# A change to a kernel

A Trainium2 kernel in raw Bass. Each change is traced through the code before it is run; then its result is given, and at the end why.

## The inputs

From the reference program:

~~~python
D_MODEL = 1024
BATCH = 1
SEQ = 256
DEPTH = 2
GDN_HEADS = D_MODEL // 256
GDN_DK = 128
GDN_DV = 128
GDN_CONV = 4
GDN_CHUNK = 64
MOBA_HEADS = D_MODEL // 128
MOBA_DH = 64
MOBA_BLOCK = 256
MOBA_TOPK = 3
MOBA_QCHUNK = 32
ROPE_DIMS = MOBA_DH // 4
ROPE_THETA = 500000.0
GDN_QK_W = GDN_HEADS * GDN_DK
GDN_V_W = GDN_HEADS * GDN_DV
MOBA_W = MOBA_HEADS * MOBA_DH
D_MIX = GDN_V_W + MOBA_W
IN_SPLITS = (GDN_QK_W, GDN_QK_W, GDN_V_W, GDN_HEADS, GDN_HEADS, GDN_V_W, MOBA_W, MOBA_W, MOBA_W)
N_IN = sum(IN_SPLITS)
D_FF = 256 * ((8 * D_MODEL // 3 + 255) // 256)
FFN_CONV = 3
DEEPNORM_ALPHA = (2 * DEPTH) ** 0.25
DEEPNORM_BETA = (8 * DEPTH) ** -0.25
LN_EPS = 1e-5
NORM_EPS = 1e-6
DEPTH_2 = 1
HEAD_DIM = 64
N_DIFF_HEADS = D_MODEL // 2 // (2 * HEAD_DIM)
DIFF_WIDTH = N_DIFF_HEADS * 2 * HEAD_DIM
N_DIL_HEADS = D_MODEL // 2 // HEAD_DIM
DIL_WIDTH = N_DIL_HEADS * HEAD_DIM
MIX_WIDTH = DIFF_WIDTH + DIL_WIDTH
DIL_PATTERNS = ((128, 1), (512, 4), (2048, 16))
def setup_inputs(seed=0):
    out = dict(first_inputs(seed))
    for name, value in second_inputs(seed + 1).items():
        if name != "x":
            out[name + "_2"] = value
    return out
def setup_inputs(seed=0):
    import zlib
    import numpy as np
    out = dict(_drawn_inputs(seed))
    spreads = {}
    factors = {'gdn_norm_g': 5.669,
     'ffn_conv_b': 5.227,
     'norm1_g_2': 2.776,
     'lam_q2_2': 5.885,
     'lam_k2_2': 4.862,
     'subln_g_2': 4.244,
     'norm2_g_2': 3.745,
     'norm_f_g_2': 2.871}
    for name, (base, spread) in spreads.items():
        noise = np.random.default_rng([zlib.crc32(name.encode()), seed]).standard_normal(out[name].shape)
        drawn = base * np.exp(spread * noise) if base else spread * noise
        out[name] = __import__('jax').numpy.asarray(drawn.astype(out[name].dtype))
    for name, factor in factors.items():
        out[name] = (out[name] * factor).astype(out[name].dtype)
    return out
~~~

## The kernel

This version passes the check below. Parts that the changes do not touch are left out, as marked.

~~~python
import numpy as np
from contextlib import ExitStack
import concourse.bass as bass
from concourse import mybir
F32 = mybir.dt.float32
U32 = mybir.dt.uint32
ACT = mybir.ActivationFunctionType
ALU = mybir.AluOpType
AX = mybir.AxisListType
P = 128
S = 256
T = S // P
D = 1024
KT = D // P
DEPTH = 2
H = 4
DK = 128
CHUNK = 64
FF = 2816
# ... lines 20 to 23 left out
BUCKETS, BIAS_HEADS = 32, 12
# ... lines 25 to 31 left out
OFF = {"q": 0, "k": 512, "v": 1024, "ab": 1536, "z": 1544, "qb": 2056, "kb": 2568, "vb": 3080}
# ... lines 33 to 37 left out
CHUNKS, PAIRS = S // CHUNK, H // 2
# ... lines 39 to 43 left out
PAIR_AT = [(u, kk, n) for u, n in enumerate(DOWN_PAIRS) for kk in range(n)]
# ... lines 45 to 49 left out
GU_RING = 4
HALF = FF // 2
HT = HALF // P
PIECES = [(0, 512), (512, 512), (1024, 384)]
DOWN_CHUNKS = [(1024, 3), (0, 2), (256, 2), (512, 2), (768, 2)]
D_RING, DOWNS = len(DOWN_CHUNKS), 2 * len(DOWN_CHUNKS)
UP_BANKS = (0, 1, 4, 5)
# ... lines 57 to 62 stand in the diff
H2_BANKS = (0, 1, 4, 5)
HID_BANKS, OUT_BANK = (3, 4, 6), (4, 0)
def constants():
    i = np.arange(P)[:, None]
# ... lines 67 to 70 left out
    parts = {
        "ident": (i == j) * 1.0,
# ... lines 73 to 75 left out
        "half": same * 1.0,
# ... lines 77 to 83 left out
    for m in range(2 * H):
# ... lines 85 to 105 left out
def bias_tables():
    rel = np.arange(-(S - 1), S + 1)
    n = np.abs(rel)
    half, exact = BUCKETS // 2, BUCKETS // 4
# ... lines 110 to 132 left out
def build(nc, a, out, scratch, CAT):
    ctx = ExitStack()
    with ctx:
        free = SBUF_FLOATS
        arena = ctx.enter_context(nc.sbuf_tensor("arena", [P, free], F32))
        banks = ctx.enter_context(nc.psum_tensor("bank", [P, 8 * 512], F32))
        ps = [banks[:, 512 * i:512 * i + 512] for i in range(8)]
        sems = {}
        def sem(name):
            if name not in sems:
                sems[name] = ctx.enter_context(nc.semaphore(name))
            return sems[name]
# ... lines 145 to 149 left out
            def take(self, *dims):
                n = int(np.prod(dims))
                assert self.at + n <= self.hi, (dims, self.at, n, self.hi)
                v = arena[:, self.at:self.at + n]
                self.at += n
                if len(dims) == 2:
                    v = v.rearrange("p (x y) -> p x y", y=dims[1])
                if len(dims) == 3:
                    v = v.rearrange("p (x y z) -> p x y z", y=dims[1], z=dims[2])
                if len(dims) == 4:
                    v = v.rearrange("p (x y z w) -> p x y z w", y=dims[1], z=dims[2], w=dims[3])
                return v
# ... lines 162 to 165 left out
        ident, ones = table("ident"), table("ones")
        ln_eps, norm_eps, subln_eps = (table("eps")[:, i:i + 1] for i in range(3))
        x = keep.take(T, D)
        xT = keep.take(KT, S)
# ... lines 170 to 178 left out
        gate_up_ring = Region(ring_at, free).take(GU_RING, 2, FF)
# ... lines 180 to 187 left out
        ln_g, ln_b = layer_scratch.take(D), layer_scratch.take(D)
# ... lines 189 to 227 left out
        low_sums, middle_sums, high_sums = (Region(lo, hi) for lo, hi in ((feed_forward.at, second_small_at),
                                            (second_small_at + P + 4 * DH + 8, after_experts_ring), (after_experts_ring + D + 320 + D, a_end)))
        weight_sums = [r.take(3, 512) for r in (middle_sums,) * 3 + (high_sums,) * 2]
        hidden_sums = [r.take(3, P) for r in (low_sums,) * 3 + (middle_sums,) * 2]
        shared_sum = high_sums.take(512)
        second_scratch = Region(after_experts_ring, free)
        gain = second_scratch.take(D)
        c_tiny = second_scratch.take(320)
# ... lines 236 to 243 stand in the diff
        va, vd = second_attention.take(T, 512), second_attention.take(T, 512)
        scores_2 = second_attention.take(4, 2, S)
        probs_t_2 = second_attention.take(2, 4, S)
        diff_out = second_attention.take(T, 512)
        bias_scratch = Region(a_end, free)
        distance_bias, bucket_table, bucket_bias = bias_scratch.take(2 * S), bias_scratch.take(2 * S), bias_scratch.take(BIAS_HEADS)
        mix_flat = mixT.rearrange("p x y -> p (x y)")
        expert_gate = mix_flat[:, 0:HALF]
        ahead_gate = expert_gate, const[:, CAT["cum"][0]:CAT["cum"][0] + HALF]
# ... lines 253 to 258 stand in the diff
        second_tiny_at = [0]
        def second_tiny(*dims):
            n = int(np.prod(dims))
            v = c_tiny[:, second_tiny_at[0]:second_tiny_at[0] + n]
            second_tiny_at[0] += n
# ... lines 264 to 276 left out
        routing = xT.rearrange("p x y -> p (x y)")[0:NE, 1280:2048].rearrange("p (x y) -> p x y", y=S)
# ... lines 278 to 280 left out
        def _(sp):
            sp.dma_start(x[:, 0, :], a["x"][0, 0:P, :]).then_inc(sem("x_in0"), 16)
            sp.sem_inc(sem("rows_used"), ROW_UNITS)
# ... lines 284 to 295 left out
            def stream(l, u, halves, before=None):
                name, value = before or (used(l, u - RING) if u >= RING else used(l - 1, UNITS + u - RING))
                sp.wait_ge(sem(name), value)
                for to_, from_ in halves:
                    sp.dma_start(to_, from_).then_inc(sem(f"slot_in{u % RING}"), 16)
# ... lines 301 to 311 left out
            for l in range(DEPTH):
                name, value = used(l - 1, UNITS - RING)
                sp.wait_ge(sem(name), value)
                for j in range(2):
                    w_ = a["w_in"][bass.ds(l, 1), :, OFF["k"] + 256 * j:OFF["k"] + 256 * j + 256].rearrange("o (k p) n -> p (o k) n", p=P)
                    sp.dma_start(slot(0, 512)[:, :, 256 * j:256 * j + 256], w_).then_inc(sem("first_columns" if j == 0 else "slot_in0"), 16)
                for u in (2, 1) + tuple(range(3, len(UNITS_IN))):
                    name = UNITS_IN[u]
                    stream(l, u, columns(a["w_in"], l, OFF[name], AB_COLUMNS if name == "ab" else 512, u))
                    if u == RING - 1:
                        sp.wait_ge(sem("x_rows"), at(l, "x_rows", 2))
                        c = a["gdn_conv_w"][bass.ds(l, 1)].rearrange("o j (t p) -> (o j t) p", p=P)
                        sp.dma_start(conv_rows[0:48, 0, :], c).then_inc(sem("conv_in"), 16)
                        f = a["ffn_conv_w"][bass.ds(l, 1)].rearrange("o j (t p) -> (o j t) p", p=P)
                        sp.dma_start(conv_rows[0:88, 1, :], f[0:88, :]).then_inc(sem("conv_in"), 16)
                        sp.dma_start(conv_rows[0:44, 2, :], f[88:132, :]).then_inc(sem("conv_in"), 8 * 2)
                        sp.dma_start(conv_rows[44:88, 2, :], a["ffn_conv_b"][bass.ds(l, 1)].rearrange("o (t p) -> (o t) p", p=P)).then_inc(sem("conv_in"), 16)
                        for i in range(2):
                            for to_, name_ in ((dt_bias, "gdn_dt_bias"), (a_log, "gdn_a_log")):
                                sp.dma_start(to_[CHUNK * i:CHUNK * i + CHUNK, :], a[name_][bass.ds(l, 1), i, :].broadcast_to([CHUNK, PAIRS])).then_inc(sem("small_in"), 16)
                        sp.dma_start(norm_gain, a["gdn_norm_g"][bass.ds(l, 1), :].rearrange("o p -> p o")).then_inc(sem("small_in"), 16)
                        sp.dma_start(ln_g, bcast(a["ln1_g"], l, D)).then_inc(sem("ln1_in"), 16)
                        sp.dma_start(ln_b, bcast(a["ln1_b"], l, D)).then_inc(sem("ln1_in"), 16)
                for i in range(2):
                    stream(l, U_OUT + i, rows(a["w_out"], l, 4 * i, 4, U_OUT + i))
                for i in range(11):
# ... lines 338 to 342 left out
                    if i == RING - 1:
                        sp.wait_ge(sem("x_rows"), at(l, "x_rows", 4))
                        sp.dma_start(ln_g, bcast(a["ln2_g"], l, D)).then_inc(sem("ln2_in"), 16)
                        sp.dma_start(ln_b, bcast(a["ln2_b"], l, D)).then_inc(sem("ln2_in"), 16)
                k0 = 0
                for i, n in enumerate(DOWN_PAIRS):
# ... lines 349 to 352 left out
            for u, c in enumerate(UNITS_IN_2):
                stream(DEPTH, u, columns(a["w_in_2"], 0, c, 512, u), ("projected_2", 2 * (u - RING + 1)) if u >= RING else None)
            sp.sem_inc(sem("gate_up_free"), GU_RING)
            sp.sem_inc(sem("down_free"), D_RING)
            def gate_up(e, k, slot_, ahead=0):
                to_ = gate_up_extra if slot_ == EXTRA else gate_up_ring[:, slot_]
                for n, w in enumerate(("w_gate_2", "w_up_2")):
                    sp.dma_start(to_[:, n, :], a[w][0, ahead:][bass.ds(e, 1), k * P:(k + 1) * P, :].rearrange("o p n -> (o p) n")
                                 ).then_inc(sem(f"gu_in{slot_}"), 16)
            def down(e, j, ahead=0):
                b = j % D_RING
                c0, r = DOWN_CHUNKS[b]
                lo = j // D_RING * HALF + c0
                sp.dma_start(down_ring[b].rearrange("p r n -> p (r n)"), a["w_down_2"][0, ahead:][bass.ds(e, 1), lo:lo + r * P, :].rearrange("o (p r) n -> (o p) (r n)", p=P)
# ... lines 367 to 372 stand in the diff
            for k in (0, D_RING - 1):
                down(0, k)
            sp.wait_ge(sem("projected_2"), 12)
# ... lines 376 to 381 stand in the diff
            down(0, 1)
            sp.wait_ge(sem("rows_used"), (DEPTH + 1) * ROW_UNITS + 2)
            gate_up(0, 2, 2)
# ... lines 385 to 390 stand in the diff
                    gate_up(e, k, (k + GU_RING - 1) % GU_RING, ahead)
            def stream_down(e, ks, ahead=0):
                for k in ks:
                    sp.wait_ge(sem("down_free"), e * DOWNS + (ahead * DOWNS + k + 1))
                    down(e, k, ahead)
            for k in range(GU_RING + 1, KT):
                sp.wait_ge(sem("gate_up_free"), k)
# ... lines 398 to 409 stand in the diff
            with sp.Fori(1, NE - 2) as e:
                stream_gate_up(e, range(1, KT), 1)
                stream_down(e, range(D_RING), 1)
                stream_gate_up(e, range(1), 2)
                stream_down(e, range(D_RING, DOWNS), 1)
            stream_gate_up(NE - 1, range(1, KT))
            stream_down(NE - 1, range(DOWNS))
            for t in range(T):
                for h in range(2):
                    cs = slice(h * 512, (h + 1) * 512)
                    sp.wait_ge(sem("final_rows"), 2 * t + h + 1)
                    sp.dma_start(out[0, t * P:(t + 1) * P, cs], x[:, t, cs]).then_inc(sem("stored"), 16)
            sp.wait_ge(sem("stored"), 32 * T)
        @block.gpsimd
        def _(pool):
# ... lines 425 to 432 left out
            for l in range(DEPTH):
# ... lines 434 to 439 left out
                if l == 0:
                    pool.wait_ge(sem("bias_out"), 16)
                    for n in range(4):
                        pool.wait_ge(sem("up_product"), 4 + 3 * n)
                        hs = slice(3 * n, 3 * n + 3)
                        pool.dma_start(scratch[hs, 2 * S:].rearrange("h (p n) -> h p n", p=P), scratch[hs, 0:2 * S].unsqueeze(1).broadcast_to([3, P, 2 * S])).then_inc(sem("bias_out"), 16)
            pool.wait_ge(sem("rows_used"), DEPTH * ROW_UNITS + 1)
            pool.dma_start(gain, a["norm1_g_2"].broadcast_to([P, D])).then_inc(sem("gain_in1"), 16)
# ... lines 448 to 450 left out
            for h in range(H):
                pool.dma_start(bias_diff[:, h, :], bias_of(h)).then_inc(sem("bias_back"), 16)
            pool.dma_start(subln_gain, a["subln_g_2"].broadcast_to([P, P])).then_inc(sem("second_small_in"), 16)
            for n, name in enumerate(("lam_q1_2", "lam_k1_2", "lam_q2_2", "lam_k2_2")):
# ... lines 455 to 458 left out
            for h in range(2 * H):
                pool.dma_start(bias_dil[:, h, :], bias_of(H + h)).then_inc(sem("bias_back"), 16)
            pool.wait_ge(sem("h1_rows"), T)
            pool.dma_start(gain, a["norm2_g_2"].broadcast_to([P, D])).then_inc(sem("gain_in2"), 16)
            pool.wait_ge(sem("h2_rows"), T)
            pool.dma_start(gain, a["norm_f_g_2"].broadcast_to([P, D])).then_inc(sem("gain_in3"), 16)
        LAYER_PAIRS = [("causal", n) for n in range(4)]
        SECOND_PAIRS = [("diff", n) for n in range(4)] + [("dil", n) for n in range(4)]
# ... lines 467 to 484 left out
        def _(pe):
            mm, tr = nc.tensor.matmul, nc.tensor.transpose
# ... lines 487 to 502 left out
            def channels(u, j0, bank, t=None, step=1, half=None):
                w = slot(u, 512)
                lo, n = (0, S) if t is None else (t * P, P)
# ... lines 506 to 515 left out
            def down_product(l, between, between_pair):
                def product(m, i):
# ... lines 518 to 530 left out
                    return mm(ps[PRODUCT_BANK[m]][:, :], left, right, start=(i == 0), stop=(i == KP - 1))
# ... lines 532 to 557 left out
                for m in LAST_ORDER:
                    for i in range(STREAMED_PAIRS, KP):
                        if m == 1:
                            raw_ready(i)
                        elif m == 6:
# ... lines 563 to 565 left out
                        last = product(m, i)
                        if m == 7 and unit_ends(i):
                            last.then_inc(sem("rows_used"), 1)
                    if m != 7:
                        last.then_inc(sem("product_done"), 1)
                if between_pair is None:
                    between()
            def attention(l, pairs, at_step={}):
                n = 2 * len(pairs)
                for i in range(n + 4):
                    if i < n:
                        kind, pr = pairs[i // 2]
                        q, k, _, E, PT = attention_operands(kind)
                        banks, before = score_banks(kind, i), i - (2 if kind == "causal" else 1)
                        if before >= 0:
                            pe.wait_ge(sem("scores_biased"), at(l, "scores_biased", before + 1))
                        n_ = keys(kind, i % 2)
                        for m in range(2):
                            last = mm(ps[banks[m]][:, 0:n_], q[64 * m:64 * m + 64, pr, (i % 2) * P:(i % 2 + 1) * P],
                                      k[64 * m:64 * m + 64, pr, 0:n_], start=True, stop=True)
                        last.then_inc(sem("scores"), 1)
                    if i in at_step:
                        at_step[i]()
                    if 2 <= i < n + 2:
                        b = i - 2
                        kind, pr = pairs[b // 2]
# ... lines 592 to 596 left out
                        for m in range(1 if kind == "diff" else 2):
                            for kt in range(keys(kind, b % 2) // P):
                                last = tr(ps[transposed_bank(kind, b)][:, (2 * m + kt) * P:(2 * m + kt + 1) * P], E[:, b % 4, m, kt * P:(kt + 1) * P], ident)
                        last.then_inc(sem("probs_transposed"), 1)
                    if i >= 5 and i % 2 == 1:
                        pi = (i - 5) // 2
                        kind, pr = pairs[pi]
                        _, _, v, _, PT = attention_operands(kind)
                        pe.wait_ge(sem("probs_copied"), at(l, "probs_copied", 2 * pi + 2))
                        apart = 1 if kind == "causal" else 2
                        if pi >= apart:
                            pe.wait_ge(*out_read(l, pairs, pi - apart))
                        bank = ps[attended_bank(kind, pi)]
                        if kind == "diff":
                            for t in range(T):
                                for kt in range(T):
                                    last = mm(bank[:, t * P:(t + 1) * P], PT[:, pi % 2, kt, t * P:(t + 1) * P],
                                              v[:, kt, pr * P:(pr + 1) * P], start=(kt == 0), stop=(kt == T - 1))
                        else:
                            for m in range(2):
                                for kt in range(T):
                                    q0 = kt * P if kind == "causal" else 0
                                    last = mm(bank[64 * m:64 * m + 64, q0:S], v[:, kt, (2 * pr + m) * DH:(2 * pr + m + 1) * DH],
                                              PT[:, pi % 2, 2 * m + kt, q0:S], start=(kt == 0), stop=(kt == T - 1))
                        last.then_inc(sem("attended"), 1)
            pe.wait_ge(sem("ident_in"), 16)
            def first_tile(rows):
                pe.wait_ge(sem("x_rows"), rows)
                transpose_x(x, 0, "x0_transposed")
            first_tile(1)
            for l in range(DEPTH):
                def dense(i, quarter):
# ... lines 629 to 636 left out
                    if i >= 12:
                        ks = range(2 * quarter, 2 * quarter + 2)
                        for k in ks:
                            last = mm(ps[bank][:, :], xT[:, k, j0 * P:(j0 + 1) * P], slot(u, 512)[:, k, :], start=(k == 0), stop=(k == KT - 1))
                    else:
                        j, c = quarter // 2, (j0 + quarter // 2) * P
                        ks = range(4 * (quarter % 2), 4 * (quarter % 2) + 4)
                        for k in ks:
                            last = mm(ps[bank][:, j * S:(j + 1) * S], slot(u, 512)[:, k, c:c + P], xT[:, k, :], start=(k == 0), stop=(k == KT - 1))
# ... lines 646 to 656 left out
                HALVES = [slice(CHUNK * i, CHUNK * i + CHUNK) for i in range(2)]
# ... lines 658 to 663 left out
                if l == 0:
                    pe.wait_ge(sem("bias_in"), 48)
                    mm(ps[3][0:BIAS_HEADS, :], bucket_bias[0:BUCKETS + 1, :], bucket_table[0:BUCKETS + 1, :], start=True, stop=True).then_inc(sem("bias_product"), 1)
# ... lines 667 to 674 left out
                tr(ps[2][:, 0:48], conv_rows[0:48, 0, :], ident[0:48, 0:48]).then_inc(sem("conv_transposed"), 1)
# ... lines 676 to 704 left out
                mm(ps[3][:, 40:56], ones, g_by_head.rearrange("p x y -> p (x y)"), start=True, stop=True).then_inc(sem("cumulated"), 1)
# ... lines 706 to 714 left out
                def blocks(t):
# ... lines 716 to 816 left out
                def mix_half(n):
                    m, half = n // 2, n % 2
# ... lines 819 to 882 left out
            L = DEPTH
            pe.wait_ge(sem("x0_copied"), at(L, "x0_copied", 1))
            for n in range(AHEAD):
                if n % 2 == 0:
                    unit_in(L, n // 2)
# ... lines 888 to 891 left out
            pe.wait_ge(sem("x1_copied"), at(L, "x1_copied", 2))
# ... lines 893 to 895 left out
            def second_piece(p):
# ... lines 897 to 899 left out
                if quarter == 0:
                    if i == 0:
                        unit_in(L, u)
                    pe.wait_ge(sem("projected_2_read"), n - 1)
                if u in (2, 5):
                    for k in range(2 * quarter, 2 * quarter + 2):
                        last = mm(bank[:, :], xT[:, k, i * P:(i + 1) * P], slot(u, 512)[:, k, :], start=(k == 0), stop=(k == KT - 1))
                else:
                    j, c = quarter // 2, (2 * i + quarter // 2) * P
                    for k in range(4 * (quarter % 2), 4 * (quarter % 2) + 4):
                        last = mm(bank[:, j * S:(j + 1) * S], slot(u, 512)[:, k, c:c + P], xT[:, k, :], start=(k == 0), stop=(k == KT - 1))
                if quarter == 3:
                    last.then_inc(sem("projected_2"), 1)
            def diff_rows_transposed(t):
                pe.wait_ge(sem("projected_2_read"), 11 + t)
                pe.wait_ge(sem("diff_rows"), t + 1)
                for h in range(H):
                    last = tr(ps[4 + t][:, h * P:(h + 1) * P], diff_out[:, t, h * P:(h + 1) * P], ident)
                last.then_inc(sem("diff_transposed"), 1)
            def diff_mix_half(q):
                m, half = q // 2, q % 2
                t, nh = m // 2, m % 2
                if q == 0:
                    unit_in(L, 6)
                if q in (0, 2):
                    pe.wait_ge(sem("diff_mixed"), m + 1)
                if half == 0 and m >= 2:
                    pe.wait_ge(sem("partial_added"), at(L, "partial_added", m - 1))
                for k in range(2 * half, 2 * half + 2):
                    last = mm(ps[4 + m % 2][:, :], mixT[:, k, t * P:(t + 1) * P], slot(6, 1024)[:, k, nh * 512:(nh + 1) * 512], start=(k == 0), stop=(k == 3))
                if half:
                    last.then_inc(sem("mix_partial"), 1)
            def second_fill(i):
                for p in SECOND_FILL.get(i, ()):
                    second_piece(p)
                if i in (3, 4, 7, 11, 13):
                    pe.wait_ge(sem("projected_2_read"), {3: 4, 4: 6, 7: 9, 11: 10, 13: 12}[i])
                if i in (15, 16):
                    diff_rows_transposed(i - 15)
                if i >= 16:
                    diff_mix_half(2 * (i - 16))
                    diff_mix_half(2 * (i - 16) + 1)
            pe.wait_ge(sem("projected_2_read"), 3)
            attention(L, SECOND_PAIRS, {i: lambda i=i: second_fill(i) for i in range(20)})
            def rows_transposed(t):
                pe.wait_ge(sem("second_rows"), t + 1)
                for kh in range(2):
                    for k in range(4):
                        last = tr(ps[H2_BANKS[2 * t + kh]][:, k * P:(k + 1) * P], x[:, t, (4 * kh + k) * P:(4 * kh + k + 1) * P], ident)
                    last.then_inc(sem("h2_transposed"), 1)
            def logits(t, ks):
                if ks[0] == 0:
                    pe.wait_ge(sem("h2_copied"), 2 * t + 2)
                for k in ks:
                    last = mm(ps[2 + t][:, 0:NE], xT[:, k, t * P:(t + 1) * P], router_w[:, k, :], start=(k == 0), stop=(k == KT - 1))
                if ks[-1] == KT - 1:
# ... lines 956 to 962 stand in the diff
                    if t == 0:
                        pe.wait_ge(sem("attended_read"), at(L, "attended_read", k + 1))
                    elif k == 1:
                        rows_transposed(0)
                    for nh in range(2):
                        last = mm(ps[ROWS_BANKS[2 * t + nh]][:, :], mixT[:, 4 + k, t * P:(t + 1) * P], slot(7, 1024)[:, k, nh * 512:(nh + 1) * 512], start=(k == 0), stop=(k == 3))
                last.then_inc(sem("rows_used" if t else "rows_t0"), 2 if t else 1)
            logits(0, range(6))
            rows_transposed(1)
            logits(0, range(6, KT))
            logits(1, range(KT))
            keep_clock(1)
            for t in range(T):
                pe.wait_ge(sem("affinities"), t + 1)
                tr(ps[6 + t][0:NE, t * P:(t + 1) * P], router[:, t, 0:NE], ident).then_inc(sem("affinities_transposed"), 1)
            keep_clock(4)
            def token_columns(tokens, ready, bank, done):
                pe.wait_ge(sem(ready), 1)
                for t in range(T):
                    last = tr(ps[bank][:, NE * t:NE * t + NE], tokens[:, t * P:(t + 1) * P], ident[0:NE, 0:NE])
# ... lines 983 to 987 left out
            def rows_gathered(done):
                for t in range(T):
                    pe.wait_ge(sem("one_hot"), T * done - T + t + 1)
                    for q in range(4):
                        last = mm(ps[7][32 * q:32 * q + 32, 0:256], one_hot[:, t, 32 * q:32 * q + 32], normed_rows[:, t, 256 * q:256 * q + 256], start=(t == 0), stop=(t == T - 1))
                last.then_inc(sem("rows_gathered"), 1)
                pe.wait_ge(sem("pair_ready"), done)
                for t in range(T):
                    last = mm(ps[2][:, 400:402], one_hot[:, t, :], chosen_pair[:, t, :], start=(t == 0), stop=(t == T - 1))
                last.then_inc(sem("places_found"), 1)
            def gathered_transposed(done):
                pe.wait_ge(sem("gathered_copied"), done)
                for h in range(2):
                    last = tr(ps[7][:, 256 + h * P:256 + (h + 1) * P], gathered[:, h * P:(h + 1) * P], ident)
# ... lines 1002 to 1005 left out
            def keep_clock_on_rows():
                mm(ps[1][:, :], ident, normed_rows[:, 0, 0:512], start=True, stop=True)
            def expert(e, first=False):
                pe.wait_ge(sem("expert_tokens"), e + 1)
                if not first:
                    pe.wait_ge(sem("expert_added"), e * T)
                for k in range(KT):
                    if first and k == EXTRA:
                        s_, weights = EXTRA, gate_up_extra
                        pe.wait_ge(sem(f"gu_in{EXTRA}"), 32)
                    elif first:
                        n = k if k < EXTRA else k - 1
                        s_, weights = n % GU_RING, gate_up_ring[:, n % GU_RING]
                        pe.wait_ge(sem(f"gu_in{s_}"), 32 * (n // GU_RING + 1))
                    else:
                        n = k + GU_RING - 1
# ... lines 1022 to 1034 stand in the diff
                    pe.wait_ge(sem("expert_hidden"), e * 3 + b + 1)
                    for m in (2 * b, 2 * b + 1):
# ... lines 1037 to 1043 stand in the diff
                    if j > D_RING + 1:
                        keep_clock_on_rows()
                    pe.wait_ge(sem(f"d_in{b}"), e * 32 + 16 * (half + 1))
                    for r in range(n):
                        for q in range(4):
                            last = mm(ps[5][32 * q:32 * q + 32, 0:256], hidden_t[:, c0 // P + r, 32 * half:32 * half + 32], down_ring[b][:, r, 256 * q:256 * q + 256],
                                      start=(j == 0 and r == 0), stop=(j == DOWNS - 1 and r == n - 1))
                    last.then_inc(sem("down_free"), 1)
                    if j == D_RING - 1:
                        rows_gathered(e + 2)
                    if j == D_RING:
# ... lines 1055 to 1057 left out
                for t in range(T):
                    for q in range(4):
                        rows = slice(32 * q, 32 * q + 32)
                        last = mm(ps[OUT_BANK[t] + q][:, 0:256], placing[rows, t * P:(t + 1) * P], out_quarters[rows, :], start=True, stop=True)
# ... lines 1062 to 1064 left out
                expert(e)
        @block.scalar
        def _(act):
            f = nc.scalar.activation
            def copy_x1T(l, n):
                act.wait_ge(sem("x1_transposed"), at(l, "x1_transposed", 2 * n + 2))
                f(xT[:, 4:8, P:2 * P], ps[7][:, :].rearrange("p (x y) -> p x y", y=P), ACT.Copy).then_inc(sem("x1_copied"), 1)
            def attention(l, pairs, at_step={}):
                n = 2 * len(pairs)
                for i in range(n + 5):
                    if i < n:
                        E = attention_operands(pairs[i // 2][0])[3]
                        act.wait_ge(sem("scores_biased"), at(l, "scores_biased", i + 1))
                        n_ = keys(pairs[i // 2][0], i % 2)
                        for m in range(2):
                            last = f(E[:, i % 4, m, 0:n_], E[:, i % 4, m, 0:n_], ACT.Exp, bias=neg_max[:, i % 4, m:m + 1], accum_out=exp_sum[:, i % 4, m:m + 1])
                        last.then_inc(sem("exps"), 1)
                    if i in at_step:
                        at_step[i]()
                    if 2 <= i < n + 2:
                        b = i - 2
                        kind, pr = pairs[b // 2]
                        PT = attention_operands(kind)[4]
                        act.wait_ge(sem("probs_transposed"), at(l, "probs_transposed", b + 1))
                        if b // 2 >= 2:
                            act.wait_ge(sem("attended"), at(l, "attended", b // 2 - 1))
                        w = 2 if kind == "diff" else 4
                        kts = T * P // keys(kind, b % 2)
                        f(PT[:, b // 2 % 2, 0:w:kts, (b % 2) * P:(b % 2 + 1) * P],
                          ps[transposed_bank(kind, b)][:, 0:w * P].rearrange("p (x y) -> p x y", y=P)[:, ::kts, :], ACT.Copy).then_inc(sem("probs_copied"), 1)
                    if i >= 6 and i % 2 == 0:
                        pi = (i - 6) // 2
                        kind, pr = pairs[pi]
                        if kind != "diff":
                            act.wait_ge(sem("attended"), at(l, "attended", pi + 1))
                            f(mixT[:, 4 + pr, :], ps[attended_bank(kind, pi)][:, 0:S], ACT.Copy).then_inc(sem("attended_read"), 1)
            act.dma_start(const[:, 0:2 * P + 4], a["consts"][:, 0:2 * P + 4]).then_inc(sem("ident_in"), 16)
            for l in range(DEPTH):
# ... lines 1103 to 1176 left out
                for half in range(2):
                    act.wait_ge(sem("kv_rows"), at(l, "kv_rows", 3 + half))
# ... lines 1179 to 1228 left out
                if l == DEPTH - 1:
                    act.wait_ge(sem("x_rows"), at(l, "x_rows", 5))
                    f(mix_flat[:, 0:D], x[:, 0, :], ACT.Square, accum_out=sum_sq[:, 0:1])
                    act.drain()
                    f(inv_rms[:, 0:1], sum_sq[:, 0:1], ACT.Sqrt, scale=1.0 / D, bias=norm_eps).then_inc(sem("first_rms_root"), 1)
                layer_norm_root(1, 1)
            L = DEPTH
            def rms(n, t):
                if n == 0:
                    act.wait_ge(sem("x_rows"), at(L, "x_rows", t + 1))
                elif n == 1:
# ... lines 1240 to 1243 left out
                if n == 1:
                    act.wait_ge(sem("h2_transposed"), 2 * t + 1)
                    f(xT[:, 0:4, t * P:(t + 1) * P], ps[H2_BANKS[2 * t]][:, :].rearrange("p (x y) -> p x y", y=P), ACT.Copy).then_inc(sem("h2_copied"), 1)
                act.drain()
                f(inv_rms[:, t:t + 1], sum_sq[:, t:t + 1], ACT.Sqrt, scale=1.0 / D, bias=norm_eps).then_inc(sem("rms_root"), 1 if n else 2)
            rms(0, 1)
            copy_x1T(L, 0)
# ... lines 1251 to 1260 left out
            def diff_squares(pi):
                act.wait_ge(sem("diff_read"), pi + 1)
                for t in range(T):
                    f(qaT[:, pi, t * P:(t + 1) * P], diff_out[:, t, pi * P:(pi + 1) * P], ACT.Square, accum_out=lambda_parts[:, 4 * t + pi:4 * t + pi + 1])
            def diff_roots():
                diff_squares(H - 1)
                act.drain()
                f(lambda_parts, lambda_parts, ACT.Sqrt, scale=1.0 / P, bias=subln_eps).then_inc(sem("diff_root"), 1)
            def diff_mixed(t):
                act.wait_ge(sem("diff_transposed"), t + 1)
                f(mixT[:, 0:4, t * P:(t + 1) * P], ps[4 + t][:, :].rearrange("p (x y) -> p x y", y=P), ACT.Copy).then_inc(sem("diff_mixed"), 1)
            attention(L, SECOND_PAIRS, {i: lambda n=n: copy_projected(n) for i, n in SECOND_READS.items()}
                      | {i: lambda pi=pi: diff_squares(pi) for pi, i in enumerate((8, 9, 11))} | {13: diff_roots, 15: lambda: diff_mixed(0), 16: lambda: diff_mixed(1)})
            def copy_gathered(done):
                act.wait_ge(sem("rows_gathered"), done)
                f(gathered, ps[7][:, 0:256], ACT.Copy).then_inc(sem("gathered_copied"), 1)
            for t in range(T):
                rms(1, t)
            for t in range(T):
                act.wait_ge(sem("router_bias"), t + 1)
                f(router[:, t, 0:NE], ps[2 + t][:, 0:NE], ACT.Exp, scale=inv_rms[:, t:t + 1], bias=rmax[:, t:t + 1], accum_out=rsum[:, t:t + 1]).then_inc(sem("router_exps"), 1)
            copy_gathered(1)
            with act.Fori(0, NE) as e:
                for b, (c0, n) in enumerate(PIECES):
                    act.wait_ge(sem("gate_up_free"), GU_RING + e * KT + KT)
                    f(expert_gate[0:64, c0:c0 + n], ps[b][0:64, 0:n], ACT.Silu).then_inc(sem("expert_silu"), 1)
                for b, (c0, n) in enumerate(PIECES):
# ... lines 1288 to 1291 left out
                act.wait_ge(sem("down_free"), e * DOWNS + DOWNS + D_RING)
# ... lines 1293 to 1297 left out
        def _(v):
            w = nc.vector
            def attention(l, pairs, at_step={}):
                n = 2 * len(pairs)
                for i in range(n + 5):
                    if i in at_step:
                        at_step[i]()
                    if i < n:
                        kind, pr = pairs[i // 2]
                        E, t = attention_operands(kind)[3], i % 2
                        v.wait_ge(sem("scores"), at(l, "scores", i + 1))
                        if i >= 4:
                            v.wait_ge(sem("probs_transposed"), at(l, "probs_transposed", i - 3))
                        n_ = keys(kind, t)
                        for m in range(2):
                            if kind == "causal":
                                bias = table("causal")
                            else:
                                bias = bias_diff[:, pr, :] if kind == "diff" else bias_dil[:, 2 * pr + m, :]
                            w.scalar_tensor_tensor(E[:, i % 4, m, 0:n_], ps[score_banks(kind, i)[m]][:, 0:n_], DH ** -0.5, bias[:, P - P * t:P - P * t + n_], ALU.mult, ALU.add)
                        v.drain()
                        w.tensor_reduce(neg_max[:, i % 4, :], E[:, i % 4, :, 0:n_], AX.X, ALU.max, negate=True).then_inc(sem("scores_biased"), 1)
                    if 1 <= i <= n:
                        b = i - 1
                        kind, pr = pairs[b // 2]
                        E = attention_operands(kind)[3]
                        v.wait_ge(sem("exps"), at(l, "exps", b + 1))
                        w.reciprocal(inv_sum[:, b % 4, :], exp_sum[:, b % 4, :])
                        v.drain()
                        if kind == "diff":
                            w.tensor_scalar(inv_sum[:, b % 4, 1:2], inv_sum[:, b % 4, 1:2], neg_lambda, None, ALU.mult)
                            v.drain()
                            w.tensor_scalar(E[:, b % 4, 1, :], E[:, b % 4, 1, :], inv_sum[:, b % 4, 1:2], None, ALU.mult)
                            v.drain()
                            w.scalar_tensor_tensor(E[:, b % 4, 0, :], E[:, b % 4, 0, :], inv_sum[:, b % 4, 0:1], E[:, b % 4, 1, :], ALU.mult, ALU.add).then_inc(sem("probs"), 1)
                        else:
                            n_ = keys(kind, b % 2)
                            for m in range(2):
                                last = w.tensor_scalar(E[:, b % 4, m, 0:n_], E[:, b % 4, m, 0:n_], inv_sum[:, b % 4, m:m + 1], None, ALU.mult)
                            last.then_inc(sem("probs"), 1)
                    if i >= 6 and i % 2 == 0:
                        pi = (i - 6) // 2
                        kind, pr = pairs[pi]
                        if kind == "diff":
                            v.wait_ge(sem("attended"), at(l, "attended", pi + 1))
                            w.tensor_copy(diff_out[:, :, pr * P:(pr + 1) * P], ps[attended_bank(kind, pi)][:, 0:S].rearrange("p (t n) -> p t n", n=P)).then_inc(sem("diff_read"), 1)
# ... lines 1344 to 1350 left out
            def copy_x1T(l, n):
                v.wait_ge(sem("x1_transposed"), at(l, "x1_transposed", 2 * n + 1))
                w.tensor_copy(xT[:, 0:4, P:2 * P], ps[6][:, :].rearrange("p (x y) -> p x y", y=P)).then_inc(sem("x1_copied"), 1)
# ... lines 1354 to 1432 left out
            for l in range(DEPTH):
# ... lines 1434 to 1504 left out
                def half(y, t):
                    return y[:, 4 * t:4 * t + 4, :]
                def level(lv, t):
                    w.tensor_mul(half(level_part, t), half(A_all, t), for_blocks(f"level{lv}", 4)).then_inc(sem("level_masked"), 1)
# ... lines 1509 to 1516 left out
                for t in range(2):
                    w.tensor_sub(half(inverse, t), for_blocks("ident64", 4), half(level_part, t))
                    v.wait_ge(sem("x_product"), at(l, "x_product", t + 1))
                    w.tensor_sub(half(inverse_t, t), for_blocks("ident64", 4), in_blocks(4 + t, 0, 4)).then_inc(sem("inverse_updated"), 1)
# ... lines 1521 to 1601 left out
                def down_sums(i):
                    u, kk, n = PAIR_AT[i]
                    if kk == 0:
                        r, k = (U_DOWN + u) % RING, (U_DOWN + u) // RING
                        first = 16 if r == 0 else 0
                        v.wait_ge(sem(f"slot_in{r}"), l * (UNITS // RING * 32 - first) + 32 * (k + 1) - first)
# ... lines 1608 to 1645 left out
            def rms(n, t, dst, done):
# ... lines 1647 to 1652 left out
                for h in range(parts):
                    cs = slice(h * D // parts, (h + 1) * D // parts)
                    w.scalar_tensor_tensor(dst[:, t, cs], x[:, t, cs], inv_rms[:, t:t + 1], gain[:, cs], ALU.mult, ALU.mult).then_inc(sem(done), 1)
            L = DEPTH
# ... lines 1657 to 1675 left out
            v.wait_ge(sem("bias_back"), 16 * H)
# ... lines 1677 to 1686 left out
            def diff_partial(m):
                v.wait_ge(sem("mix_partial"), at(L, "mix_partial", m + 1))
                xs = x[:, m // 2, (m % 2) * 512:(m % 2 + 1) * 512]
                w.tensor_add(xs, xs, ps[4 + m % 2][:, :]).then_inc(sem("partial_added"), 1)
            attention(L, SECOND_PAIRS, {8: lambda: v.wait_ge(sem("bias_back"), 16 * BIAS_HEADS), 15: diff_scaled, 17: lambda: diff_partial(0), 18: lambda: diff_partial(1),
                                        19: lambda: diff_partial(2), 20: lambda: diff_partial(3)})
            v.drain()
            def second_rows(t):
                if t == 0:
                    v.wait_ge(sem("rows_t0"), at(L, "rows_t0", 1))
# ... lines 1697 to 1703 left out
                w.tensor_copy(xT[:, 4:8, t * P:(t + 1) * P], ps[H2_BANKS[2 * t + 1]][:, :].rearrange("p (x y) -> p x y", y=P)).then_inc(sem("h2_copied"), 1)
# ... lines 1705 to 1707 left out
            def router_bias(t):
                v.wait_ge(sem("logits"), t + 1)
# ... lines 1710 to 1759 left out
            def expert(e):
# ... lines 1761 to 1763 left out
                for b, (c0, n) in enumerate(PIECES):
                    v.wait_ge(sem("expert_silu"), e * 3 + b + 1)
                    for odd in range(2):
                        m = 2 if odd == 0 or b < 2 else 1
                        if b < 2:
                            blocks = lambda y: y.rearrange("p (s n r) -> p r s n", n=P, r=2)[:, odd, :, :]
                        else:
                            blocks = lambda y: y.rearrange("p (n r) -> p r n", r=3)[:, odd::2, :]
# ... lines 1772 to 1774 left out
                v.wait_ge(sem("down_free"), e * DOWNS + DOWNS + D_RING)
# ... lines 1776 to 1808 left out
~~~

## The check

Each version is built for the chip and then run in the instruction-level simulator with its race detector on. The run must end, and the outputs must be finite and agree with the reference within bounds. A version can fail by a data race, a semaphore race, a deadlock, NaN or inf, wrong values, a read of memory that it has not written, or a refusal by the build. The simulator fills memory that was never written with NaN and refuses most reads of bytes that still belong to an earlier tile.

## Change 1, to the kernel above

~~~diff
--- before.py
+++ after.py
@@ -57,6 +57,8 @@
 SECOND_BANKS = (0, 1, 4, 5, 4, 5, 4, 5, 4, 5, 4, 5)
 SECOND_FILL = {**{i: range(3 * i, 3 * i + 3) for i in range(8)}, 8: (24,), 9: (25,), 10: (26, 27), 11: (28, 29), 12: (30, 31)}
 SECOND_READS = {1: 4, 2: 5, 3: 6, 5: 7, 6: 8, 7: 9, 10: 10, 12: 11}
+FIRST_ORDER = (1, 2, 0, 3, 4)
+FIRST_LAST = max(DOWNS // 2 + FIRST_ORDER.index(b) for b in range(3)) + 1
 AHEAD = 3
 EXTRA = GU_RING
 ROWS_BANKS = (2, 3, 6, 7)
@@ -236,8 +238,9 @@
         bias_dil = Region(second_scratch.at, free).take(2 * H, 3 * P)
         normed_rows = second_scratch.take(T, D)
         out_quarters = second_scratch.take(D // 4)
-        second_scratch.take(2 * H * 3 * P - T * D - D // 4)
+        after_quarters = second_scratch.take(2 * H * 3 * P - T * D - D // 4)
         gate_up_extra = second_scratch.take(2, FF)
+        after_extra = second_scratch.take(512)
         bias_diff = Region(CAT["cum"][0], CAT["tok_row"][0]).take(H, 3 * P)
         second_attention = Region(after_ring, after_experts_ring)
         qaT, kaT, qdT, kdT = (second_attention.take(4, S) for _ in range(4))
@@ -253,6 +256,8 @@
         expert_x = xT.rearrange("p x y -> p (x y)")[:, 0:KT * CAP].rearrange("p (k s) -> p k s", s=CAP)
         placing = xT.rearrange("p x y -> p (x y)")[:, 256:512]
         hidden_t = xT.rearrange("p x y -> p (x y)")[:, 512:512 + (HT + 1) * 64].rearrange("p (k s) -> p k s", s=64)
+        hidden_flat = xT.rearrange("p x y -> p (x y)")[:, 512:1024]
+        ahead_up = {(0, 0): hidden_flat, (0, 1): after_extra, (2, 0): after_quarters[:, 0:384], (2, 1): after_quarters[:, 384:768]}
         hidden = xT.rearrange("p x y -> p (x y)")[:, 1280:1280 + 6 * P].rearrange("p (m n) -> p m n", n=P)
         gathered = mix_flat[:, HALF:HALF + 256]
         one_hot = mix_flat[:, HALF + 256:HALF + 512].rearrange("p (t n) -> p t n", n=P)
@@ -367,6 +372,10 @@
                              ).then_inc(sem(f"d_in{b}"), 16)
             def gate_ahead(half):
                 sp.dma_start(ahead_gate[half], a["w_gate_2"][0, 0, (EXTRA + 1) * P:(EXTRA + 2) * P, half * HALF:half * HALF + HALF]).then_inc(sem("gate_ahead_in"), 16)
+            def up_ahead(b, half):
+                c0, n = PIECES[b]
+                lo = half * HALF + c0
+                sp.dma_start(ahead_up[b, half], a["w_up_2"][0, 0, (EXTRA + 1) * P:(EXTRA + 2) * P, lo:lo + n]).then_inc(sem("gate_ahead_in"), 16)
             gate_up(0, 4, EXTRA)
             for i in range(2):
                 stream(DEPTH, 6 + i, rows(a["w_out_2"], 0, 4 * i, 4, 6 + i), ("projected_2", 2 * (3 + i)))
@@ -376,6 +385,9 @@
             gate_up(0, 0, 0)
             sp.wait_ge(sem("scores_biased"), at(DEPTH, "scores_biased", 2 * H))
             gate_ahead(1)
+            up_ahead(2, 0)
+            up_ahead(2, 1)
+            up_ahead(0, 1)
             sp.wait_ge(sem("attended"), at(DEPTH, "attended", 8))
             gate_up(0, 1, 1)
             gate_up(0, 3, 3)
@@ -385,6 +397,8 @@
             for k in range(2, D_RING - 1):
                 down(0, k)
             gate_ahead(0)
+            sp.wait_ge(sem("logits"), T)
+            up_ahead(0, 0)
             def stream_gate_up(e, ks, ahead=0):
                 for k in ks:
                     sp.wait_ge(sem("gate_up_free"), e * KT + (ahead * KT + k + 1))
@@ -398,12 +412,15 @@
                 if k > EXTRA + 1:
                     gate_up(0, k, (k - 1) % GU_RING)
                     continue
-                for half in range(2):
-                    cs = slice(half * HALF, half * HALF + HALF)
-                    sp.dma_start(gate_up_ring[:, 0, 1, cs], a["w_up_2"][0, 0, k * P:(k + 1) * P, cs]).then_inc(sem("gu_in0"), 16)
+                c0, n = PIECES[1]
+                w_ = a["w_up_2"][0, 0, k * P:(k + 1) * P, :].rearrange("p (h n) -> p h n", n=HALF)[:, :, c0:c0 + n]
+                sp.dma_start(gate_up_ring[:, 0, 1, :].rearrange("p (h n) -> p h n", n=HALF)[:, :, c0:c0 + n], w_).then_inc(sem("gu_in0"), 32)
             stream_gate_up(1, range(0, 2))
-            stream_down(0, range(D_RING, DOWNS))
+            for i, b in enumerate(FIRST_ORDER):
+                sp.wait_ge(sem("down_free"), D_RING + i + 1)
+                down(0, D_RING + b)
             stream_gate_up(1, range(2, KT))
+            sp.wait_ge(sem("down_free"), D_RING + FIRST_LAST)
             stream_down(1, range(D_RING))
             stream_gate_up(2, range(1))
             stream_down(1, range(D_RING, DOWNS))
@@ -956,7 +973,7 @@
                     last.then_inc(sem("logits"), 1)
             def keep_clock(n, blocks=4):
                 for _ in range(n):
-                    mm(ps[0][:, 0:blocks * P], ident, xT[:, 0:blocks, 0:P], start=True, stop=True)
+                    mm(ps[0][:, 0:blocks * P], ident, x[:, 0, 0:blocks * P], start=True, stop=True)
             unit_in(L, 7)
             for t in range(T):
                 for k in range(4):
@@ -1022,13 +1039,15 @@
                         s_, weights = n % GU_RING, gate_up_ring[:, n % GU_RING]
                         pe.wait_ge(sem(f"gu_in{s_}"), e * (KT // GU_RING * 32) + 32 * (n // GU_RING))
                     if first and k == EXTRA + 1:
-                        pe.wait_ge(sem("gate_ahead_in"), 32)
+                        pe.wait_ge(sem("gate_ahead_in"), 6 * 16)
                     for b, (c0, n) in enumerate(PIECES):
                         for q in range(4):
                             c = (q % 2) * HALF + c0
                             w = weights[:, q // 2, c:c + n]
                             if first and k == EXTRA + 1 and q < 2:
                                 w = ahead_gate[q][:, c0:c0 + n]
+                            elif first and k == EXTRA + 1 and b != 1:
+                                w = ahead_up[b, q % 2]
                             last = mm(ps[b][32 * q:32 * q + 32, 0:n], expert_x[:, k, :], w, start=(k == 0), stop=(k == KT - 1))
                     last.then_inc(sem("gate_up_free"), 1)
                 for b, (c0, n) in enumerate(PIECES):
@@ -1037,7 +1056,7 @@
                         last = tr(ps[HID_BANKS[b]][:, (m % 2) * P:(m % 2 + 1) * P], hidden[:, m, :], ident)
                     last.then_inc(sem("expert_hidden_transposed"), 1)
                 for j in range(DOWNS):
-                    half, b = j // D_RING, j % D_RING
+                    half, b = j // D_RING, FIRST_ORDER[j % D_RING] if first else j % D_RING
                     c0, n = DOWN_CHUNKS[b]
                     if half == 0:
                         pe.wait_ge(sem("expert_hidden_copied"), e * 3 + c0 // 512 + 1)
~~~

### Trace

1. The diff, hunk by hunk.
- Constants: `FIRST_ORDER = (1, 2, 0, 3, 4)`. `FIRST_LAST` = 5 + max(2, 0, 1) + 1 = 8.
- Allocation: the gap after `out_quarters` is named `after_quarters`; `after_extra` takes 512 new floats.
- `hidden_flat` = flat xT[512:1024]; `ahead_up` maps four pieces to buffers.
- `up_ahead(b, half)`: a DMA of `w_up_2` k-tile 5 that adds 16 to `gate_ahead_in`.
- Three `up_ahead` calls after `gate_ahead(1)`; `up_ahead(0, 0)` after a wait on `logits`.
- k = 5: two DMAs of 16 become one DMA of 32 on `gu_in0`, piece 1 only.
- The second-half down loads of expert 0 follow `FIRST_ORDER`; one new `down_free` wait.
- `keep_clock` reads `x` instead of `xT`.
- PE waits for `gate_ahead_in` ≥ 96, reads `ahead_up`, and takes expert 0's down chunks in `FIRST_ORDER`.

2. Layout in `second_scratch`, in floats from the start of `bias_dil`. `bias_dil = Region(second_scratch.at, free).take(2 * H, 3 * P)` spans 8·384 = 3072 floats and does not advance `second_scratch`.
- `normed_rows`: 0..2048.
- `out_quarters`: 2048..2304.
- `after_quarters`: 3072 − 2048 − 256 = 768 floats, 2304..3072.
- `gate_up_extra` starts at 3072, and `after_extra` follows it.

Head h of `bias_dil` spans 384h..384h+384. Head 6 is 2304..2688 and head 7 is 2688..3072. So `ahead_up[2, 0]` is exactly `bias_dil[:, 6, :]` and `ahead_up[2, 1]` is exactly `bias_dil[:, 7, :]`. `after_extra` lies outside the alias. `SBUF_FLOATS` is in lines left out, so the space total cannot be formed.

3. When are heads 6 and 7 read? `SECOND_PAIRS` is four "diff" pairs, then four "dil" pairs, n = 16. At step i VectorE takes `kind, pr = pairs[i // 2]` and `bias = ... bias_dil[:, 2 * pr + m, :]`.
- i = 0..7: "diff", reading `bias_diff`; these give `scores_biased` counts 1..8.
- i = 8, 9: pr = 0, heads 0 and 1.
- i = 14, 15: pr = 3, heads 6 and 7; counts 15 and 16.

Heads 6 and 7 are live until count 16.

4. What guards the new DMAs? The line before them is `sp.wait_ge(sem("scores_biased"), at(DEPTH, "scores_biased", 2 * H))`, count 8. It serves `gate_ahead(1)`, whose target `const[:, CAT["cum"][0]:...]` overlays `bias_diff`, last read at i = 7. Then come `up_ahead(2, 0)` and `up_ahead(2, 1)` with no wait between. The earlier SP waits are `projected_2` ≥ 12 and smaller ones. PE raises `projected_2` from `second_piece`, and `SECOND_FILL` places the last piece at step 12 (`12: (30, 31)`). At that step PE has waited for `scores_biased` counts only up to `before + 1` = 12, plus `slot_in`, `probs`, `probs_copied` and read waits of earlier steps. None of these implies count 15 or 16. The wait that would cover them, `sp.wait_ge(sem("attended"), at(DEPTH, "attended", 8))`, comes after the three calls. The DMA writes into heads 6 and 7 and the `scalar_tensor_tensor` reads at i = 14, 15 are therefore unordered.

5. The same bytes have a second writer. GpSimd runs `pool.dma_start(bias_dil[:, h, :], bias_of(H + h)).then_inc(sem("bias_back"), 16)` for h = 0..7. VectorE waits `bias_back` ≥ 16·12 at step 8, before it gives count 9. SP's wait for count 8 alone does not imply this. `projected_2` ≥ 12 follows PE step 12, which follows counts up to 12, so the GpSimd writes are ordered before the SP writes through that chain. Write-after-write closes; the read conflict of step 4 stays open. On a schedule where the DMA lands first, the biases of heads 6 and 7 become weight values: finite and wrong. Under the race detector the unordered pair is reported at whichever access comes second.

6. `up_ahead(0, 0)` into xT[512:1024], which is k = 2 and 3 of `xT`. Its readers are the projections (done at `projected_2` 12) and `logits`, whose last matmul raises `logits`; the Trainium skill page "TensorE: Matmul & The Clock Gate" states that matmuls end in program order, so `logits` ≥ T = 2 covers all of them. `keep_clock` formerly read `xT[:, 0:blocks, 0:P]` after `logits`; it now reads `x[:, 0, 0:512]`, fp32 in SBUF, 512 columns into `ps[0]`, one bank. Tile 0 of `x` was written before `second_rows`, which `rows_transposed(0)` waits for. The next use of those xT bytes is `hidden_t` (512..1280), written after `expert_hidden_transposed`, after the k = 5 matmuls that read `hidden_flat`. The writers of `hidden_t` are in lines left out.

7. Counts on `gate_ahead_in`: `gate_ahead` twice and `up_ahead` four times give 6·16 = 96, equal to the PE wait. The wait is for the full total, so partial sums from several DMAs in flight cannot meet it early. Shapes: piece 0 has 512 columns (`hidden_flat`, `after_extra`), piece 2 has 384 (the two halves of `after_quarters`). They match.

8. `gu_in0` at k = 5. One DMA adds 32; the Trainium skill page "DMA: Bandwidth & Descriptors" says the sequencer adds the excess for larger multiples of 16. PE waits n = 4, s_ = 0, 32·2 = 64, with 32 from k = 0. The excess is posted without waiting for data, but 64 still needs all engine increments, and the next load into slot 0 waits on `gate_up_free`. The view `[P, 2, 512]` at c0 = 512 covers columns 512..1024 and 1920..2432, the columns PE reads for b = 1, q = 2, 3 (`c = (q % 2) * HALF + c0`).

9. Down ring for expert 0. `down_free` starts at 5. PE trip j = 0 uses b = 1 and raises it to 6; SP waits 6 and loads `down(0, 6)`, slot 1. j = 2 uses b = 0, count 8, SP loads slot 0. j = 4 uses b = 4, count 10, slot 4. Each reload follows its own slot's release. For expert 1, `stream_down` waits 11 + k. Second-half releases: slot 1 at 11, slot 2 at 12, slot 0 at 13, slot 3 at 14, slot 4 at 15. The new wait is 5 + 8 = 13, covering slots 0, 1, 2; slot 3 waits 14 and slot 4 waits 15. All five are covered. The `start`/`stop` flags depend on j, so they still mark the first and last matmul, and `expert_hidden_copied` uses `c0 // 512 + 1` of the chosen chunk.

10. Weighing. The down ring, the counts and the `hidden_flat` load close. The fault found is step 4: SP's DMAs overwrite `bias_dil` heads 6 and 7 after count 8, while VectorE reads them at counts 15 and 16, with nothing ordering the two on any schedule. Wrong values would follow only at the final comparison; the race is met first, during the second attention. A space refusal for `after_extra` cannot be judged from the printed lines. The forecast is a data race.

Verdict before the run: it fails with a data race (chance of passing: 4 in 100).

### Result

The version failed with a data race.

~~~text
RaceCondition: Single-core race (core 0)
READ(arena) without proper synchronization with prior op WRITE(arena) that updates gate_ahead_in to 32, but this READ only waited on gate_ahead_in >= 0. The prior op is SDMA packets on HWDGE queue of SP (qSPDynamicHW) engines 0,1,2,3,4,5,6,7,8,9,10,11,12,13,14,15 (#162 on engine 0).
Prior Instruction I-287 :  SP DMACopy out=[dt.float32@arena_set+45957:[[53200, 128], [1, 384]]] in=[dt.float32@in_w_up_2_set+1803264:[[2816, 128], [1, 384]]] queue=qSPDynamicHW mode=Copy oob_is_err=True cce_op=AluOpType.bypass single_packet=False ant_dge_precooked=True  update:S[gate_ahead_in]+=16
Current Instruction I-7300 : DVE TensorScalarPtr wait:S[probs_transposed]>=27 out=[dt.float32@arena_set+32069:[[53200, 128], [1, 256]]] in=[dt.float32@bank_set+1024:[[4096, 128], [1, 256]], 0.125, dt.float32@arena_set+46085:[[53200, 128], [1, 256]]] op0=AluOpType.mult reverse0=False op1=AluOpType.add reverse1=False apply_transpose=False is_tensor_scalar_addr=False is_scalar_tensor_tensor=True is_tensor_tensor_scan=False negate_second_output=False 
~~~

## Trying a fix

Step 4 found it. `gate_ahead_in` reaches 32 with `up_ahead(2, 0)`, whose write starts at 45957; the read at 46085 lies 128 floats in, head 6 at i = 14, m = 0. The wait 27 is `probs_transposed`, 16 + 11. The head 7 load has the same fault.

~~~diff
--- before.py
+++ after.py
@@ -386,8 +386,8 @@
             sp.wait_ge(sem("scores_biased"), at(DEPTH, "scores_biased", 2 * H))
             gate_ahead(1)
+            up_ahead(0, 1)
+            sp.wait_ge(sem("attended"), at(DEPTH, "attended", 8))
             up_ahead(2, 0)
             up_ahead(2, 1)
-            up_ahead(0, 1)
-            sp.wait_ge(sem("attended"), at(DEPTH, "attended", 8))
             gate_up(0, 1, 1)
             gate_up(0, 3, 3)
~~~

The eighth `attended` follows `probs_copied` 16, hence both last score steps and every read of `bias_dil`. Both loads now come after it; `after_extra` lies outside the alias and stays early. Six loads still give 96, and the PE wait comes later, so no cycle appears. The build placed `after_extra`. What remains is a second fault hidden behind the first: left-out users of `xT`, `x` or the last floats of the arena, or the 32-count increment. A pass is likely. Chance of passing: 84 in 100.

The patched version passed the check.

The run confirms that the two piece 2 loads, placed after the existing `attended` wait, no longer race with the bias reads; the patched version was not run on a chip. The patch cures the fault. It gives up only the issue of these loads before that wait; `up_ahead(0, 1)` stays early. The link from `probs_copied` 16 to the last score step needs no left-out PE line: ScalarE waits for `scores_biased` 16 before its copy. The other hunks were not tested alone.

## Why change 1 failed

An aliased buffer may be overwritten only after its last read is ordered before the write; the rule comes from the code and the message. The count-8 guard suits `gate_ahead(1)`, which overlays `bias_diff`, read only at steps 0..7. Before the change the gap had no name, and the printed lines show no SP load into it during the second attention.

A chip could be harmed: the Trainium skill page "Trainium Architecture — The Big Picture" says engines synchronize only through semaphores, so a DMA landing early turns the bias into weights (not run).

The trace in hindsight. Steps 2 to 4 decided it, and they hold. The result settles the space total that steps 2 and 10 left open: the build accepted `after_extra`. Step 4 rested partly on left-out lines (the piece and bank counts of `second_piece`, `at`), and step 6 on left-out lines for `x` tile 0 and the writers of `hidden_t`. The patched version keeps the lines of steps 6 to 9 as the change wrote them and passes, in line with those steps.

To carry over. When a change names a formerly unused gap in a scratch region and loads into it early, compute its offsets against every view that covers the same floats, such as one taken without advancing the region, and check that the load is ordered after the last use of the overlapped part through those views.
